# A change to a kernel

A Trainium2 kernel in Tile. Each change is traced through the code before it is run; then its result is given, and at the end why.

## The inputs

From the reference program:

~~~python
D_MODEL = 1024
BATCH = 1
SEQ = 512
DEPTH = 2
HEAD_DIM = 64
BLOCK = 128
A_HEADS = 8
A_PATTERNS = ((128, 1), (512, 4), (2048, 16))
A_WIDTH = A_HEADS * HEAD_DIM
B_HEADS = 4
B_QK_DIM = HEAD_DIM
B_V_DIM = 2 * HEAD_DIM
B_WIDTH = B_HEADS * B_V_DIM
C_HEADS = 8
C_Q_RANK = 768
C_KV_RANK = 256
C_NOPE = 64
C_ROPE = 32
C_V = 64
C_WIDTH = C_HEADS * C_V
ROPE_THETA = 10000.0
REL_BUCKETS = 32
REL_MAX_DIST = 2048
IN_SIZES = (A_WIDTH, A_WIDTH, A_WIDTH,
            2 * B_HEADS * B_QK_DIM, 2 * B_HEADS * B_QK_DIM, B_WIDTH,
            C_Q_RANK, C_KV_RANK, C_ROPE)
D_IN = 3 * A_WIDTH + 4 * B_HEADS * B_QK_DIM + B_WIDTH + C_Q_RANK + C_KV_RANK + C_ROPE
N_BRANCH = 3
FFN_HIDDEN = -(-8 * D_MODEL // (3 * 256)) * 256
EPS = 1e-6
NEG = -1e30
kernel_name = 'hybrid_gated_dilated_diff_mla_block'
_drawn_inputs = setup_inputs
def setup_inputs(seed: int = 0) -> dict:
    key = jax.random.key(seed)
    ks = jax.random.split(key, 24)
    f32 = jnp.float32
    def nrm(k, shape, scale):
        return jax.random.normal(k, shape, f32) * scale
    def gain(k, shape):
        return 1.0 + 0.05 * jax.random.normal(k, shape, f32)
    return {
        'x': nrm(ks[0], (BATCH, SEQ, D_MODEL), 1.0),
        'rel_bias_table': nrm(ks[1], (REL_BUCKETS, A_HEADS + B_HEADS), 0.5),
        'ln_mix_g': gain(ks[2], (DEPTH, D_MODEL)),
        'w_in': nrm(ks[3], (DEPTH, D_MODEL, D_IN), D_MODEL ** -0.5),
        'lambda_q1': nrm(ks[4], (DEPTH, B_QK_DIM), 0.1),
        'lambda_k1': nrm(ks[5], (DEPTH, B_QK_DIM), 0.1),
        'lambda_q2': nrm(ks[6], (DEPTH, B_QK_DIM), 0.1),
        'lambda_k2': nrm(ks[7], (DEPTH, B_QK_DIM), 0.1),
        'diff_subln_g': gain(ks[8], (DEPTH, B_V_DIM)),
        'mla_q_norm_g': gain(ks[9], (DEPTH, C_Q_RANK)),
        'w_uq': nrm(ks[10], (DEPTH, C_Q_RANK, C_HEADS * (C_NOPE + C_ROPE)), C_Q_RANK ** -0.5),
        'mla_kv_norm_g': gain(ks[11], (DEPTH, C_KV_RANK)),
        'w_ukv': nrm(ks[12], (DEPTH, C_KV_RANK, C_HEADS * (C_NOPE + C_V)), C_KV_RANK ** -0.5),
        'w_gate': nrm(ks[13], (DEPTH, D_MODEL, N_BRANCH * D_MODEL), D_MODEL ** -0.5),
        'b_gate': nrm(ks[14], (DEPTH, N_BRANCH * D_MODEL), 0.1),
        'w_br_a': nrm(ks[15], (DEPTH, A_WIDTH, D_MODEL), A_WIDTH ** -0.5),
        'w_br_b': nrm(ks[16], (DEPTH, B_WIDTH, D_MODEL), B_WIDTH ** -0.5),
        'w_br_c': nrm(ks[17], (DEPTH, C_WIDTH, D_MODEL), C_WIDTH ** -0.5),
        'w_o': nrm(ks[18], (DEPTH, D_MODEL, D_MODEL), D_MODEL ** -0.5),
        'ln_ffn_g': gain(ks[19], (DEPTH, D_MODEL)),
        'w_ffn_gate': nrm(ks[20], (DEPTH, D_MODEL, FFN_HIDDEN), D_MODEL ** -0.5),
        'w_ffn_up': nrm(ks[21], (DEPTH, D_MODEL, FFN_HIDDEN), D_MODEL ** -0.5),
        'w_ffn_down': nrm(ks[22], (DEPTH, FFN_HIDDEN, D_MODEL), FFN_HIDDEN ** -0.5),
        'final_norm_g': gain(ks[23], (D_MODEL,)),
    }
def setup_inputs(seed=0):
    import zlib
    import numpy as np
    out = dict(_drawn_inputs(seed))
    spreads = {}
    factors = {'mla_q_norm_g': 8.0, 'mla_kv_norm_g': 5.442}
    for name, (base, spread) in spreads.items():
        noise = np.random.default_rng([zlib.crc32(name.encode()), seed]).standard_normal(out[name].shape)
        drawn = base * np.exp(spread * noise) if base else spread * noise
        out[name] = __import__('jax').numpy.asarray(drawn.astype(out[name].dtype))
    for name, factor in factors.items():
        out[name] = (out[name] * factor).astype(out[name].dtype)
    return out
~~~

## The kernel

This version passes the check below.

~~~python
import math
from collections import deque
import numpy as np
import concourse.bass as bass
import concourse.tile as tile
from concourse import mybir
F32 = mybir.dt.float32
F32R = mybir.dt.float32r
AF = mybir.ActivationFunctionType
ALU = mybir.AluOpType
PSUM = bass.MemoryType.PSUM
DRAM = bass.MemoryType.DRAM
D = 1024
S = 512
P = 128
NT = 4
KD = 8
DEPTH = 2
FF = 2816
NF = 22
HD = 64
AH, BH, CH = 8, 4, 8
CQ, CKV, CR = 768, 256, 32
EPS = 1e-6
BIG = 1e30
NSLOT = 83
DEPTH_OF_THREADS = 3
CROWD = 4.0
EARLY = -0.2
LATE = 0.3
NEAR = (8, 4, 2)
FAR = (12, 9, 8)
OFF_QA, OFF_KA, OFF_VA = 0, 512, 1024
OFF_QB, OFF_KB, OFF_VB = 1536, 2048, 2560
OFF_CQ, OFF_CKV = 3072, 3840
NORM_ROWS = {"ln_mix_g": DEPTH, "ln_ffn_g": DEPTH}
WEIGHTS = ["w_in", "w_uq", "w_ukv", "w_gate", "w_br_a", "w_br_b", "w_br_c", "w_o",
           "w_ffn_gate", "w_ffn_up", "w_ffn_down"]
def shape_constants():
    d = np.arange(S)
    lr = np.log(np.maximum(d, 1).astype(np.float32) / np.float32(16)) / np.float32(math.log(2048 / 16))
    bucket = np.where(d < 16, d, np.minimum(16 + (lr * np.float32(16)).astype(np.int32), 31))
    j = np.arange(640)
    dist = 511 - j
    dc = np.clip(dist, 0, 511)
    onehot = np.zeros((32, 640), np.float32)
    onehot[bucket[dc], j] = 1.0
    mult = ((dist >= 0) & (dist <= 128)).astype(np.int64) + (dist % 4 == 0) + (dist % 16 == 0)
    lnm = np.where((dist >= 0) & (mult > 0), np.log(np.maximum(mult, 1)), -BIG).astype(np.float32)
    caus = np.where(dist >= 0, 0.0, -BIG).astype(np.float32)
    ustat = np.concatenate([np.tile(lnm, (AH, 1)), np.tile(caus, (BH, 1))], 0).astype(np.float32)
    inv = np.float32(10000.0) ** (-np.arange(0, CR, 2, dtype=np.float32) / np.float32(CR))
    ang = np.arange(S, dtype=np.float32)[:, None] * inv[None, :]
    cos = np.cos(ang).reshape(NT, P, 16).transpose(1, 0, 2)
    sin = np.sin(ang).reshape(NT, P, 16).transpose(1, 0, 2)
    rope = np.concatenate([cos, cos, -sin, sin], axis=2).astype(np.float32)
    pk = 384 + np.arange(P)[:, None] - np.arange(S)[None, :]
    cstrip = np.where(pk >= 0, 0.0, -BIG).astype(np.float32)
    return {
        "c_onehot": onehot,
        "c_ustat": ustat,
        "c_rope": np.ascontiguousarray(rope.reshape(P, NT * 64)),
        "c_strip": cstrip,
        "c_ident": np.eye(P, dtype=np.float32),
    }
def rng(a, n):
    return np.arange(a, a + n)
class Job:
    def __init__(self, units, body, ready=None):
        self.units, self.body, self.ready = units, body, ready
        self.base = None
class Clock:
    HOP = 0.18
    def __init__(self):
        self.free = {e: 0.0 for e in ("tensor", "vector", "scalar", "gpsimd", "sync", "dma")}
        self.written, self.read = {}, {}
    def cost(self, eng, op, out, rest):
        n = out.free_size()
        psum = any(a.space == PSUM for a in [out] + rest)
        if eng == "tensor":
            return max(0.107, n / 2400)
        if eng == "scalar":
            return ((172 if psum else 224) + n) / 1400
        if eng == "vector":
            fast = op in ("tensor_scalar", "tensor_copy") and not psum
            return ((120 if psum else 58) + n * (4 if op == "reciprocal" else 0.5 if fast else 1)) / 960
        return 0.15 + n * (0.0023 if op == "tensor_tensor" else 0.001)
    def note(self, eng, op, out, rest, extra):
        free = self.free
        if op == "dma_start":
            at = max(free[eng], *(self.read.get(out.name, (0.0,))[:1]))
            free[eng] = at + (1.0 if eng == "gpsimd" else 0.45)
            free["dma"] = max(free["dma"], free[eng]) + out.nbytes() / 360e3
            self.written[out.name] = (free["dma"] + 1.5, "dma")
            return
        at = free[eng]
        for a in rest:
            t, e = self.written.get(a.name, (0.0, eng))
            at = max(at, t + (self.HOP if e != eng else 0.0))
        for a in [out] + extra:
            for seen in (self.written, self.read):
                t, e = seen.get(a.name, (0.0, eng))
                at = max(at, t + (self.HOP if e != eng else 0.0))
        end = at + self.cost(eng, op, out, rest)
        free[eng] = end
        for a in rest:
            if self.read.get(a.name, (0.0, eng))[0] <= end:
                self.read[a.name] = (end, eng)
        for a in [out] + extra:
            self.written[a.name] = (end, eng)
    def last(self, tile):
        return max(self.written.get(tile.name, (0.0,))[0], self.read.get(tile.name, (0.0,))[0])
    def ready(self, tiles):
        return max([self.written.get(t.name, (0.0,))[0] for t in tiles], default=0.0)
class Engine:
    def __init__(self, clock, name, eng):
        self.clock, self.name, self.eng = clock, name, eng
    def __getattr__(self, op):
        f = getattr(self.eng, op)
        def call(*args, **kw):
            aps = [a for a in list(args) + list(kw.values()) if isinstance(a, bass.AP)]
            extra = []
            if op == "tensor_tensor_reduce":
                extra = [aps.pop()]
            if "accum_out" in kw:
                extra = [kw["accum_out"]]
                aps = [a for a in aps if a is not kw["accum_out"]]
            self.clock.note(self.name, op, aps[0], aps[1:], extra)
            return f(*args, **kw)
        return call
class Core:
    def __init__(self, nc, clock):
        for e in ("tensor", "vector", "scalar", "gpsimd", "sync"):
            setattr(self, e, Engine(clock, e, getattr(nc, e)))
class Kernel:
    def __init__(self, tc, ap):
        self.clock = Clock()
        self.tc, self.nc, self.ap = tc, Core(tc.nc, self.clock), ap
        self.ring, self.dring = deque(), deque()
        self.uid = 0
        self.units = []
        self.w_off = 0
        self.layout = []
        self.raw, self.hi, self.lo = {}, {}, {}
        self.pd = self.ph = self.pl = 0
        self.look = NEAR
    def slot(self, dt=F32):
        self.uid += 1
        return self.slots.tile([P, 512], dt, name=f"s{self.uid}", tag="s")
    def small(self, cols, n="m"):
        self.uid += 1
        return self.sm.tile([P, cols], F32, name=f"{n}{self.uid}", tag="sm")
    def ringed(self, ring, pool, n):
        self.uid += 1
        t = pool.tile([P, 512], F32, name=f"{n}{self.uid}", tag=n)
        if len(ring) == 4:
            self.clock.read[t.name] = (self.clock.last(ring.popleft()), "ring")
        ring.append(t)
        return t
    def bank(self):
        return self.ringed(self.dring, self.pdense, "d")
    def abank(self):
        return self.ringed(self.ring, self.patt, "a")
    def abank_at(self):
        return self.clock.last(self.ring[0]) if len(self.ring) == 4 else 0.0
    def add_job(self, units, body, ready=None):
        j = Job(units, body, ready)
        j.base = len(self.units)
        self.units += units
        return j
    def _dma(self, i):
        blocks = self.units[i]
        cols = sum(len(b[3]) for b in blocks)
        t = self.slot(F32)
        off = self.w_off
        self.w_off += P * cols
        self.layout.append(blocks)
        src = self.ap["weights"][off:off + P * cols].rearrange("(p c) -> p c", p=P)
        self.nc.sync.dma_start(t[:, :cols], src)
        self.raw[i] = (t, cols)
    def _hi(self, i):
        t, cols = self.raw[i]
        h = self.slot(F32R)
        self.nc.scalar.copy(h[:, :cols], t[:, :cols])
        self.hi[i] = h
    def _lo(self, i):
        t, cols = self.raw.pop(i)
        l = self.slot(F32R)
        self.nc.vector.tensor_tensor(l[:, :cols], t[:, :cols], self.hi[i][:, :cols], op=ALU.subtract)
        self.lo[i] = l
    def load_ahead(self, n):
        while self.pd < n:
            self._dma(self.pd)
            self.pd += 1
    def prep(self, n):
        while self.ph < n:
            self._hi(self.ph)
            self.ph += 1
        while self.pl < n:
            self._lo(self.pl)
            self.pl += 1
    def ahead(self, i, most=2):
        n = len(self.units)
        ld, lh, ll = self.look
        self.load_ahead(min(n, i + 1 + ld))
        end = min(n, i + 1 + lh, max(i + 1, self.ph + most))
        while self.ph < end:
            self._hi(self.ph)
            self.ph += 1
        end = min(n, i + 1 + ll, max(i + 1, self.pl + most))
        while self.pl < end:
            self._lo(self.pl)
            self.pl += 1
    def done(self, i):
        del self.hi[i], self.lo[i]
    def mm3(self, out, ah, al, bh, bl, first, last):
        mm = self.nc.tensor.matmul
        mm(out, ah, bh, start=first, stop=False)
        mm(out, ah, bl, start=False, stop=False)
        mm(out, al, bh, start=False, stop=last)
    def t_job(self, tiles, per_unit=4, halves=False, ready=None):
        blocks = [(t, kb) for t in range(len(tiles)) for kb in range(len(tiles[t][2]))]
        chunks = [blocks[i:i + per_unit] for i in range(0, len(blocks), per_unit)]
        units = [[(tiles[t][0], tiles[t][1], tiles[t][2][kb], tiles[t][3]) for t, kb in c] for c in chunks]
        def body(j):
            ps = None
            for u, c in enumerate(chunks):
                self.ahead(j.base + u)
                h, l = self.hi[j.base + u], self.lo[j.base + u]
                for o, (t, kb) in enumerate(c):
                    rhs = tiles[t][4]()
                    nk = len(tiles[t][2])
                    if kb == 0:
                        ps = self.bank()
                    cs = slice(o * P, o * P + P)
                    rh, rl = rhs[kb]
                    self.mm3(ps, h[:, cs], l[:, cs], rh, rl, kb == 0, kb == nk - 1)
                    if kb == nk - 1:
                        tiles[t][5](ps)
                    if o % 2 and o < len(c) - 1:
                        yield
                self.done(j.base + u)
                yield
        def body_halves(j):
            nu = len(chunks)
            self.ahead(j.base + nu - 1, 0)
            banks = [self.bank() for _ in tiles]
            for half in range(2):
                ms = slice(half * 256, half * 256 + 256)
                for u, c in enumerate(chunks):
                    self.ahead(j.base + nu - 1, 1)
                    h, l = self.hi[j.base + u], self.lo[j.base + u]
                    for o, (t, kb) in enumerate(c):
                        rhs = tiles[t][4]()
                        nk = len(tiles[t][2])
                        cs = slice(o * P, o * P + P)
                        rh, rl = rhs[kb]
                        self.mm3(banks[t][:, ms], h[:, cs], l[:, cs], rh[:, ms], rl[:, ms], kb == 0, kb == nk - 1)
                        if half and kb == nk - 1:
                            tiles[t][5](banks[t])
                    if half:
                        self.done(j.base + u)
                    yield
        return self.add_job(units, body_halves if halves else body, ready)
    def n_job(self, wname, layer, ks, cols, lhs, evac, groups=None, ready=None):
        w = len(cols)
        units = [[(wname, layer, k, cols)] for k in ks]
        groups = groups or [1] * len(ks)
        def body(j):
            ps = None
            k0 = 0
            for g in groups:
                for tb in range(NT):
                    if g > 1 or tb == 0:
                        self.ahead(j.base + k0 + g - 1, 3)
                    if k0 == 0:
                        if ps is None:
                            ps = [None] * NT
                        ps[tb] = self.bank()
                    for kb in range(k0, k0 + g):
                        h, l = self.hi[j.base + kb], self.lo[j.base + kb]
                        ah, al = lhs(kb, tb)
                        o = ps[tb][:, :w]
                        mm = self.nc.tensor.matmul
                        mm(o, ah, h[:, :w], start=kb == 0, stop=False)
                        mm(o, ah, l[:, :w], start=False, stop=False)
                        mm(o, al, h[:, :w], start=False, stop=kb == len(ks) - 1)
                        if g > 1 and kb == k0 + g // 2 - 1:
                            yield
                    if k0 + g == len(ks):
                        evac(tb, ps[tb])
                    if g > 1 or tb == 1:
                        yield
                for kb in range(k0, k0 + g):
                    self.done(j.base + kb)
                k0 += g
                if g == 1:
                    yield
        return self.add_job(units, body, ready)
    def dense(self, jobs):
        for j in jobs:
            yield from j.body(j)
    def weave(self, threads, jobs):
        clock, free = self.clock, self.clock.free
        waiting = deque(threads)
        active = []
        jobs = deque(jobs)
        step = None
        while True:
            while waiting and sum(w for _, w, _ in active) + waiting[0][1] <= DEPTH_OF_THREADS:
                gen, w = waiting.popleft()
                active.append([gen, w, next(gen)])
            now = free["tensor"]
            crowded = max(free["vector"], free["scalar"]) > now + CROWD
            best = None
            for th in active:
                at = th[2]()
                if at is not None and (best is None or at < best[0]):
                    if at <= now + EARLY:
                        best = (at, th)
                        break
                    best = (at, th)
            late = 0.0
            if step is None:
                late = None
                if jobs:
                    late = jobs[0].ready() if jobs[0].ready else 0.0
                    if late is not None and len(self.dring) == 4:
                        late = max(late, clock.last(self.dring[0]))
            blocked = late is None
            if best and ((best[0] <= now + EARLY and not crowded) or blocked
                         or (late > now + LATE and best[0] < late)):
                th = best[1]
                th[2] = next(th[0], None)
                if th[2] is None:
                    active.remove(th)
                continue
            if blocked:
                assert not active and not waiting and not jobs, "no piece can be issued"
                return
            if step is None:
                j = jobs.popleft()
                step = j.body(j)
            if next(step, "end") == "end":
                step = None
    def split(self, hi, lo, src, scale=None):
        if scale is None:
            self.nc.scalar.copy(hi, src)
            self.nc.vector.tensor_tensor(lo, src, hi, op=ALU.subtract)
        else:
            self.nc.scalar.activation(hi, src, AF.Copy, scale=scale)
            self.nc.vector.scalar_tensor_tensor(lo, src, scale, hi.bitcast(F32), op0=ALU.mult, op1=ALU.subtract)
    def split_new(self, src, scale=None, rows=P, cols=512):
        hi, lo = self.slot(F32R), self.slot(F32R)
        self.split(hi[:rows, :cols], lo[:rows, :cols], src, scale)
        return hi, lo
    def rstd(self, parts):
        nc = self.nc
        r = self.small(2)
        if len(parts) == 2:
            nc.gpsimd.tensor_scalar(r[:, 0:1], parts[0], parts[1], EPS, op0=ALU.add, op1=ALU.add)
        else:
            nc.gpsimd.tensor_scalar(r[:, 0:1], parts[0], EPS, None, op0=ALU.add)
        nc.gpsimd.tensor_tensor(r[:, 1:2], r[:, 0:1], self.mhalf, op=ALU.pow)
        return r[:, 1:2]
    def sumsq(self, src, out, n):
        self.nc.scalar.activation(self.junk[:, :src.shape[-1]], src, AF.Square, scale=n ** -0.5, accum_out=out)
    def bcast_row(self, dst, row, eng=None):
        (eng or self.nc.sync).dma_start(dst, bass.AP(tensor=row.tensor, offset=row.offset, ap=[[0, P]] + list(row.ap)[-1:]))
    def load_g(self, name, l, eng=None):
        g = [self.slot(F32), self.slot(F32)]
        for hf in range(2):
            self.bcast_row(g[hf], self.ap[name][l, hf * 512:hf * 512 + 512], eng)
        return g
    def norm_block(self, x, ss, g):
        nc = self.nc
        r = self.rstd([ss[:, 0:1], ss[:, 1:2]])
        out = []
        for hf in range(2):
            o = self.slot(F32)
            nc.vector.scalar_tensor_tensor(o, x[hf], r, g[hf], op0=ALU.mult, op1=ALU.mult)
            out.append(o)
        return out
    def norm_transpose(self, xn, tb, hT):
        nc = self.nc
        for hf in range(2):
            b = self.abank()
            for c in range(4):
                nc.tensor.transpose(b[:, c * P:c * P + P], xn[hf][:, c * P:c * P + P], self.ident)
            o = slice(tb * P, tb * P + P)
            hi, lo = hT[hf]
            self.split(hi[:, :, o], lo[:, :, o], b.rearrange("p (c q) -> p c q", c=4))
    def new_hT(self):
        self.uid += 1
        res = []
        for hf in range(2):
            res.append(tuple(self.hp.tile([P, 4, 512], F32R, name=f"h{self.uid}_{hf}_{i}", tag="h") for i in range(2)))
        return res
    def chunks(self, hT):
        return [(hT[c // 4][0][:, c % 4, :], hT[c // 4][1][:, c % 4, :]) for c in range(KD)]
def build(tc, ap):
    nc = tc.nc
    K = Kernel(tc, ap)
    with (
        tc.manual_schedule(),
        tc.tile_pool(name="slots", bufs=NSLOT) as K.slots,
        tc.tile_pool(name="hp", bufs=4) as K.hp,
        tc.tile_pool(name="sm", bufs=40) as K.sm,
        tc.tile_pool(name="const", bufs=1) as K.cp,
        tc.tile_pool(name="pd", bufs=4, space=PSUM) as K.pdense,
        tc.tile_pool(name="pa", bufs=4, space=PSUM) as K.patt,
        tc.tile_pool(name="dr", bufs=1, space=DRAM) as K.dram,
    ):
        program(K)
    return K.layout
def program(K):
    nc, ap = K.nc, K.ap
    ident = K.cp.tile([P, P], F32, name="ident")
    K.ident = ident
    K.junk = K.cp.tile([P, 512], F32, name="junk")
    K.mhalf = K.cp.tile([P, 1], F32, name="mhalf")
    nc.gpsimd.memset(K.mhalf, -0.5)
    rope = K.cp.tile([P, NT, 64], F32, name="rope")
    cstrip = K.cp.tile([P, 512], F32, name="cstrip")
    u_dram = K.dram.tile([AH + BH, 640], F32, name="u_dram")
    u_rep = K.dram.tile([AH + BH, P, 640], F32, name="u_rep")
    x_dram = K.dram.tile([S, D], F32, name="x_dram")
    lam = K.cp.tile([P, DEPTH], F32, name="lam")
    nlam = K.cp.tile([P, DEPTH], F32, name="nlam")
    bgate = K.cp.tile([P, DEPTH, 24], F32, name="bgate")
    gsub = K.cp.tile([P, DEPTH, P], F32, name="gsub")
    state, C, plan = {}, dict(rope=rope, cstrip=cstrip, lam=lam, nlam=nlam, bgate=bgate, gsub=gsub, x_dram=x_dram), []
    def strip(head):
        t = K.slot(F32)
        row = u_rep[head]
        nc.sync.dma_start(t, bass.AP(tensor=row.tensor, offset=row.offset + 127, ap=[[639, P], [1, 512]]))
        return t
    for l in range(DEPTH):
        layer(K, l, plan, state, strip, C)
    bias_in = (K.slot(F32), [K.slot(F32) for _ in range(2)], [K.slot(F32) for _ in range(2)])
    nc.gpsimd.dma_start(bias_in[0][:32, :AH + BH], ap["rel_bias_table"])
    for hf in range(2):
        cs = slice(hf * 320, hf * 320 + 320)
        nc.gpsimd.dma_start(bias_in[1][hf][:32, :320], ap["c_onehot"][:, cs])
    for hf in range(2):
        cs = slice(hf * 320, hf * 320 + 320)
        nc.gpsimd.dma_start(bias_in[2][hf][:AH + BH, :320], ap["c_ustat"][:, cs])
    x = [[K.slot(F32) for _ in range(2)] for _ in range(NT)]
    for tb in range(NT):
        for hf in range(2):
            nc.sync.dma_start(x[tb][hf], ap["x"][tb * P:tb * P + P, hf * 512:hf * 512 + 512])
        if tb == 0:
            nc.sync.dma_start(ident, ap["c_ident"])
            g = K.load_g("ln_mix_g", 0, nc.scalar)
        K.load_ahead((2, 5, 8, 8)[tb])
    state.update(x=x, ss=[K.small(2) for _ in range(NT)])
    lv = [K.slot(F32), K.slot(F32)]
    def load_small():
        nc.gpsimd.dma_start(rope, ap["c_rope"].rearrange("p (t c) -> p t c", t=NT))
        nc.gpsimd.dma_start(cstrip, ap["c_strip"])
        nc.gpsimd.dma_start(bgate, ap["b_gate"].rearrange("p (l c) -> p l c", l=DEPTH))
        for l in range(DEPTH):
            K.bcast_row(gsub[:, l, :], ap["diff_subln_g"][l], nc.gpsimd)
            for i, n in enumerate(("lambda_q1", "lambda_k1", "lambda_q2", "lambda_k2")):
                K.bcast_row(lv[l][:, i * 64:i * 64 + 64], ap[n][l], nc.gpsimd)
    def setup_small():
        nc.gpsimd.tensor_scalar(bgate, bgate, 0.5, None, op0=ALU.mult)
        dots = K.small(4)
        for l in range(DEPTH):
            for i in range(2):
                nc.vector.tensor_tensor_reduce(
                    K.junk[:, :64], lv[l][:, i * 128:i * 128 + 64], lv[l][:, i * 128 + 64:i * 128 + 128],
                    1.0, 0.0, ALU.mult, ALU.add, dots[:, 2 * l + i:2 * l + i + 1])
        ex = K.small(4)
        nc.scalar.activation(ex, dots, AF.Exp)
        for l in range(DEPTH):
            li = 0.8 - 0.6 * math.exp(-0.3 * l)
            nc.vector.scalar_tensor_tensor(lam[:, l:l + 1], ex[:, 2 * l:2 * l + 1], li, ex[:, 2 * l + 1:2 * l + 2],
                                           op0=ALU.add, op1=ALU.subtract)
            nc.vector.tensor_scalar(nlam[:, l:l + 1], lam[:, l:l + 1], -1.0, None, op0=ALU.mult)
            nc.vector.tensor_scalar(gsub[:, l, :], gsub[:, l, :], 1.0 - li, None, op0=ALU.mult)
    def setup_bias():
        tab, oh, us = bias_in
        banks, out = [], []
        for hf in range(2):
            banks.append(K.abank())
            nc.tensor.matmul(banks[hf][:AH + BH, :320], tab[:32, :AH + BH], oh[hf][:32, :320], start=True, stop=True)
        yield
        for hf in range(2):
            out.append(K.slot(F32))
            nc.vector.tensor_tensor(out[hf][:AH + BH, :320], banks[hf][:AH + BH, :320], us[hf][:AH + BH, :320],
                                    op=ALU.add)
        yield
        for hf in range(2):
            nc.gpsimd.dma_start(u_dram[:, hf * 320:hf * 320 + 320], out[hf][:AH + BH, :320])
        for a, b in ((0, 2), (2, 6), (6, AH + BH)):
            row = u_dram[a]
            nc.gpsimd.dma_start(u_rep[a:b], bass.AP(tensor=row.tensor, offset=row.offset,
                                                    ap=[[640, b - a], [0, P], [1, 640]]))
        yield
    C.update(setup_small=setup_small, setup_bias=setup_bias, load_small=load_small, g0=g, small_tiles=lv + [bgate, gsub])
    for step in plan:
        step()
def layer(K, l, plan, state, strip, C):
    nc, ap = K.nc, K.ap
    rope, cstrip, lam, nlam, bgate, gsub, x_dram = (C[n] for n in (
        "rope", "cstrip", "lam", "nlam", "bgate", "gsub", "x_dram"))
    V = {}
    def norm1_stats(tb):
        for hf in range(2):
            K.sumsq(state["x"][tb][hf], state["ss"][tb][:, hf:hf + 1], D)
        state["xn", tb] = K.norm_block(state["x"][tb], state["ss"][tb], state["g"])
    def h():
        return state["h"]
    def tcol(pair, kb, tb):
        hi, lo = pair[kb]
        return hi[:, tb * P:tb * P + P], lo[:, tb * P:tb * P + P]
    def hblk(kb, tb):
        return tcol(state["h"], kb, tb)
    def v_evac(key, heads, hd):
        res = [None] * NT
        def evac(tb, ps):
            hh = heads // 2
            res[tb] = [K.slot(F32R) for _ in range(2)]
            if tb == NT - 1:
                V[key] = res
            vs = [t.rearrange("p (h i c) -> p h i c", h=hh, i=2) for t in res[tb]]
            src = [ps[:, hf * 256:hf * 256 + 256].rearrange("p (h c) -> p h c", h=hh) for hf in range(2)]
            for v, p in zip(vs, src):
                nc.scalar.copy(v[:, :, 0, :], p)
            for v, p in zip(vs, src):
                nc.vector.tensor_tensor(v[:, :, 1, :], p, v[:, :, 0, :], op=ALU.subtract)
        return evac
    def q_tile(key, off, m):
        def evac(ps):
            q = [K.slot(F32R) for _ in range(2)]
            for i in range(2):
                a = slice(i * 64, i * 64 + 64)
                nc.scalar.activation(q[i][a], ps[a], AF.Copy, scale=0.125)
            for i in range(2):
                a, b = slice(i * 64, i * 64 + 64), slice(64 - i * 64, 128 - i * 64)
                nc.vector.scalar_tensor_tensor(q[i][b], ps[a], 0.125, q[i][a].bitcast(F32),
                                               op0=ALU.mult, op1=ALU.subtract)
            V[key, m] = q
        return ("w_in", l, range(KD), rng(off + m * P, P), h, evac)
    def k_tile(key, off, m):
        def evac(ps):
            k = [K.slot(F32R) for _ in range(4)]
            for i in range(2):
                a = slice(i * 64, i * 64 + 64)
                nc.scalar.copy(k[i][a], ps[a])
            for i in range(2):
                a, b = slice(i * 64, i * 64 + 64), slice(64 - i * 64, 128 - i * 64)
                nc.vector.tensor_tensor(k[2 + i][a], ps[a], k[i][a], op=ALU.subtract)
                nc.gpsimd.tensor_scalar(k[i][b], k[i][a].bitcast(F32), 1.0, 1.0, op0=ALU.mult, op1=ALU.mult)
            for i in range(2):
                a, b = slice(i * 64, i * 64 + 64), slice(64 - i * 64, 128 - i * 64)
                nc.gpsimd.tensor_scalar(k[2 + i][b], k[2 + i][a].bitcast(F32), 1.0, 1.0, op0=ALU.mult, op1=ALU.mult)
            V[key, m] = k
        return ("w_in", l, range(KD), rng(off + m * P, P), h, evac)
    def qk_stacked(q, k, i):
        def mm(out, qs, n):
            nc.tensor.matmul(out, q[i][:, qs], k[i][:, :n], start=True, stop=False)
            nc.tensor.matmul(out, q[i][:, qs], k[2 + i][:, :n], start=False, stop=True)
        return mm
    def qk_plain(q, k, rows):
        def mm(out, qs, n):
            K.mm3(out, q[0][rows, qs], q[1][rows, qs], k[0][rows, :n], k[1][rows, :n], True, True)
        return mm
    def qk_jobs(offq, offk, nq, nk, ms):
        return [K.t_job([q_tile(nq, offq, m), k_tile(nk, offk, m)]) for m in ms]
    def when(keys, tiles, banks=0):
        def at():
            if any(k not in V for k in keys):
                return None
            t = K.clock.ready(tiles())
            return max(t, K.abank_at()) if banks else t
        return at
    def score_block(mm, bias, qb, mx, sums):
        n = P * (qb + 1)
        b = K.abank()
        mm(b[:, :n], slice(qb * P, qb * P + P), n)
        t = K.slot(F32)
        nc.vector.tensor_tensor_reduce(t[:, :n], b[:, :n], bias[:, 512 - n:512], -1.0, 3e38,
                                       ALU.add, ALU.min, mx[:, qb:qb + 1])
        nc.scalar.activation(t[:, :n], t[:, :n], AF.Exp, bias=mx[:, qb:qb + 1], scale=-1.0,
                             accum_out=sums[:, qb:qb + 1])
        return t
    def scale_rows(ps, r):
        for qb in range(NT):
            n = P * (qb + 1)
            nc.gpsimd.tensor_scalar(ps[qb][:, :n], ps[qb][:, :n], r[:, qb:qb + 1], 1.0, op0=ALU.mult, op1=ALU.mult)
    def transposed(ps):
        pt = {}
        for kbs in ((0,), (1, 3), (2,)):
            yield when((), lambda: ps, 1)
            b = K.abank()
            at = {}
            o = 0
            for kb in kbs:
                at[kb] = o
                for qb in range(kb, NT):
                    nc.tensor.transpose(b[:, o:o + P], ps[qb][:, kb * P:kb * P + P], K.ident)
                    o += P
            hi, lo = K.split_new(b[:, :o], cols=o)
            for kb in kbs:
                n = S - kb * P
                pt[kb] = (hi[:, at[kb]:at[kb] + n], lo[:, at[kb]:at[kb] + n])
        return pt
    def rows_of(hd):
        return slice((hd % 2) * 64, (hd % 2) * 64 + 64)
    def head(hd, start, vkey, ykey, y):
        mm, ins, bias = yield from start(hd)
        ps, sums, mx = [], K.small(4), K.small(4)
        for qb in range(NT):
            yield when((), lambda: ins + [bias], 1)
            ps.append(score_block(mm, bias, qb, mx, sums))
        V["seen", ykey] = V.get(("seen", ykey), 0) + 1
        del mm, ins, bias
        yield when((), lambda: [sums])
        r = K.small(4)
        nc.vector.reciprocal(r, sums)
        scale_rows(ps, r)
        pt = yield from transposed(ps)
        del ps
        yield when((vkey,), lambda: [t for kb in range(NT) for t in pt[kb]] + [t for v in V[vkey] for t in v], 1)
        b = K.abank()
        for i in range(2):
            for kb in range(NT):
                v = V[vkey][kb][hd // 4][:, (hd % 4) * P:(hd % 4) * P + P]
                nc.tensor.matmul(b[:, kb * P:], v, pt[kb][i], start=i == 0 and kb == 0, stop=i == 1 and kb == NT - 1)
        t = K.slot(F32)
        m = hd // 2
        if ("part", ykey, m) not in V:
            V["part", ykey, m] = K.slot(F32)
            both = False
        else:
            both = True
        nc.scalar.copy(t[:64], b[64:128])
        nc.vector.tensor_tensor(V["part", ykey, m][rows_of(hd)], b[0:64], t[:64], op=ALU.add)
        if both:
            y[m] = K.split_new(V.pop(("part", ykey, m)))
            if len(y) == 4:
                V[ykey] = y
    def start_a(hd):
        bias = strip(hd)
        m = hd // 2
        yield when((("qa", m), ("ka", m)), lambda: V["qa", m] + V["ka", m] + [bias], 1)
        q, k = V["qa", m], V["ka", m]
        return qk_stacked(q, k, hd % 2), q + k, bias
    def low_rank_evac(key, gi, w):
        def evac(tb, ps):
            t = K.slot(F32)
            nc.scalar.copy(t[:, :w], ps[:, :w])
            V[key, tb, gi] = t
        return evac
    def low_rank_q():
        g = [K.slot(F32), K.slot(F32)]
        for gi in range(2):
            K.bcast_row(g[gi][:, :384], ap["mla_q_norm_g"][l, gi * 384:gi * 384 + 384])
        ts = []
        for tb in range(NT):
            yield when((("cq", tb, 0), ("cq", tb, 1)), lambda: [V["cq", tb, gi] for gi in range(2)])
            t = [V.pop(("cq", tb, gi)) for gi in range(2)]
            ss = K.small(2)
            for gi in range(2):
                K.sumsq(t[gi][:, :384], ss[:, gi:gi + 1], CQ)
            yield when((), lambda: [ss])
            r = K.rstd([ss[:, 0:1], ss[:, 1:2]])
            yield when((), lambda: [r] + g)
            for gi in range(2):
                nc.vector.scalar_tensor_tensor(t[gi][:, :384], t[gi][:, :384], r, g[gi][:, :384],
                                               op0=ALU.mult, op1=ALU.mult)
            ts.append(t)
        for c in range(6):
            yield when((), lambda: [t[c // 3] for t in ts], 1)
            b = K.abank()
            o = (c % 3) * P
            for tb in range(NT):
                nc.tensor.transpose(b[:, tb * P:tb * P + P], ts[tb][c // 3][:, o:o + P], K.ident)
            V["cqT", c] = K.split_new(b)
    def low_rank_kv():
        g = K.slot(F32)
        K.bcast_row(g[:, :CKV], ap["mla_kv_norm_g"][l])
        kr = K.slot(F32).rearrange("p (t c) -> p t c", t=NT)
        tmp = K.slot(F32).rearrange("p (t c) -> p t c", t=NT)
        ts = []
        for tb in range(NT):
            yield when((("ckv", tb, 0),), lambda: [V["ckv", tb, 0]])
            t = V.pop(("ckv", tb, 0))
            ss = K.small(1)
            K.sumsq(t[:, :CKV], ss, CKV)
            x = t[:, CKV:CKV + CR]
            nc.vector.tensor_tensor(kr[:, tb, :32], x, rope[:, tb, 0:32], op=ALU.mult)
            nc.vector.tensor_tensor(tmp[:, tb, 0:16], x[:, 16:32], rope[:, tb, 32:48], op=ALU.mult)
            nc.vector.tensor_tensor(tmp[:, tb, 16:32], x[:, 0:16], rope[:, tb, 48:64], op=ALU.mult)
            nc.vector.tensor_tensor(kr[:, tb, :32], kr[:, tb, :32], tmp[:, tb, :32], op=ALU.add)
            yield when((), lambda: [ss])
            r = K.rstd([ss])
            yield when((), lambda: [r, g])
            nc.vector.scalar_tensor_tensor(t[:, :CKV], t[:, :CKV], r, g[:, :CKV], op0=ALU.mult, op1=ALU.mult)
            ts.append(t)
        yield when((), lambda: [kr], 1)
        b = K.abank()
        for tb in range(NT):
            nc.tensor.transpose(b[:32, tb * P:tb * P + P], kr[:, tb, :32], K.ident)
        hi, lo = K.slot(F32R), K.slot(F32R)
        K.split(hi[64:96], lo[64:96], b[:32])
        V["krT"] = (hi, lo)
        for c in range(2):
            yield when((), lambda: ts, 1)
            b = K.abank()
            for tb in range(NT):
                nc.tensor.transpose(b[:, tb * P:tb * P + P], ts[tb][:, c * P:c * P + P], K.ident)
            V["ckvT", c] = K.split_new(b)
    def cqT(kb, tb):
        hi, lo = V["cqT", kb]
        return hi[:, tb * P:tb * P + P], lo[:, tb * P:tb * P + P]
    def uq_evac(gi):
        def evac(tb, ps):
            t = K.slot(F32)
            nc.scalar.copy(t[:, :384], ps[:, :384])
            q = t[:, :384].rearrange("p (h c) -> p h c", h=4)
            tmp = K.slot(F32)
            t1 = tmp[:, 0:128].rearrange("p (h c) -> p h c", h=4)
            t2 = tmp[:, 128:256].rearrange("p (h c) -> p h c", h=4)
            def cs(a, b):
                return rope[:, tb, a:b].unsqueeze(1).to_broadcast([P, 4, b - a])
            nc.gpsimd.tensor_tensor(t1, q[:, :, 64:96], cs(0, 32), op=ALU.mult)
            nc.gpsimd.tensor_tensor(t2[:, :, 0:16], q[:, :, 80:96], cs(32, 48), op=ALU.mult)
            nc.gpsimd.tensor_tensor(t2[:, :, 16:32], q[:, :, 64:80], cs(48, 64), op=ALU.mult)
            nc.gpsimd.tensor_tensor(q[:, :, 64:96], t1, t2, op=ALU.add)
            V["qc", tb, gi] = t
        return evac
    def ckvT_rhs():
        return [V["ckvT", 0], V["ckvT", 1]]
    def ckvT(kb, tb):
        return tcol(ckvT_rhs(), kb, tb)
    def kn_tile(m):
        cols = np.concatenate([rng((2 * m + i) * P, 64) for i in range(2)])
        def evac(ps):
            ks = [(K.slot(F32R), K.slot(F32R)) for _ in range(2)]
            for i in range(2):
                nc.scalar.copy(ks[i][0][0:64], ps[i * 64:i * 64 + 64])
                for part in range(2):
                    nc.gpsimd.tensor_scalar(ks[i][part][64:96], V["krT"][part][64:96].bitcast(F32), 1.0, 1.0,
                                            op0=ALU.mult, op1=ALU.mult)
            for i in range(2):
                hi, lo = ks[i]
                nc.vector.tensor_tensor(lo[0:64], ps[i * 64:i * 64 + 64], hi[0:64], op=ALU.subtract)
                V["kT", 2 * m + i] = ks[i]
        return ("w_ukv", l, range(2), cols, ckvT_rhs, evac)
    def start_c(hd):
        gi, o = hd // 4, (hd % 4) * 96
        yield when([("qc", tb, gi) for tb in range(NT)], lambda: [V["qc", tb, gi] for tb in range(NT)], 1)
        b = K.abank()
        for tb in range(NT):
            nc.tensor.transpose(b[:96, tb * P:tb * P + P], V["qc", tb, gi][:, o:o + 96], K.ident)
        q = K.split_new(b[:96], 96 ** -0.5, rows=96)
        yield when((("kT", hd),), lambda: list(q) + list(V["kT", hd]), 1)
        k = V.pop(("kT", hd))
        return qk_plain(q, k, slice(0, 96)), list(q) + list(k), cstrip
    def head_b(hd, y):
        bias = strip(AH + hd)
        yield when((("qb", hd), ("kb", hd)), lambda: V["qb", hd] + V["kb", hd] + [bias], 1)
        q, k = V["qb", hd], V["kb", hd]
        pr = []
        for i in range(2):
            ps, sums, mx = [], K.small(4), K.small(4)
            mm = qk_stacked(q, k, i)
            for qb in range(NT):
                if i or qb:
                    yield when((), lambda: q + k, 1)
                ps.append(score_block(mm, bias, qb, mx, sums))
            pr.append((ps, sums))
        del q, k, bias, mm
        (ps, s1), (ps2, s2) = pr
        del pr
        yield when((), lambda: [s1, s2])
        r = K.small(8)
        nc.vector.reciprocal(r[:, 0:4], s1)
        nc.vector.reciprocal(r[:, 4:8], s2)
        nc.vector.tensor_scalar(r[:, 4:8], r[:, 4:8], nlam[:, l:l + 1], None, op0=ALU.mult)
        scale_rows(ps, r)
        for qb in range(NT):
            yield when((), lambda: [ps[qb]])
            n = P * (qb + 1)
            nc.vector.scalar_tensor_tensor(ps[qb][:, :n], ps2[qb][:, :n], r[:, 4 + qb:5 + qb], ps[qb][:, :n],
                                           op0=ALU.mult, op1=ALU.add)
        del ps2
        pt = yield from transposed(ps)
        del ps
        o, tmp = K.slot(F32), K.slot(F32)
        for half in range(2):
            yield when(("vb",), lambda: [t for kb in range(NT) for t in pt[kb]] + [t for v in V["vb"] for t in v], 1)
            b = K.abank()
            for qi in range(2):
                qb = half * 2 + qi
                cs = qi * 256
                for kb in range(qb + 1):
                    v = V["vb"][kb][hd // 2][:, (hd % 2) * 256:(hd % 2) * 256 + 256]
                    cols = slice((qb - kb) * P, (qb - kb) * P + P)
                    nc.tensor.matmul(b[:, cs:cs + 256], pt[kb][0][:, cols], v, start=kb == 0, stop=False)
                    nc.tensor.matmul(b[:, cs:cs + P], pt[kb][1][:, cols], v[:, :P], start=False, stop=kb == qb)
            bb = b.rearrange("p (q i c) -> p q i c", q=2, i=2)
            hs = slice(half * 256, half * 256 + 256)
            t2 = tmp[:, hs].rearrange("p (q c) -> p q c", q=2)
            nc.scalar.copy(t2, bb[:, :, 1, :])
            nc.vector.tensor_tensor(o[:, hs].rearrange("p (q c) -> p q c", q=2), bb[:, :, 0, :], t2, op=ALU.add)
        del pt
        yield when((), lambda: [o])
        ss, r = K.small(4), K.small(8)
        for qb in range(NT):
            K.sumsq(o[:, qb * P:qb * P + P], ss[:, qb:qb + 1], P)
        yield when((), lambda: [ss])
        nc.gpsimd.tensor_scalar(r[:, 0:4], ss, EPS, None, op0=ALU.add)
        nc.gpsimd.tensor_tensor(r[:, 4:8], r[:, 0:4], K.mhalf.to_broadcast([P, 4]), op=ALU.pow)
        yield when((), lambda: [r])
        for qb in range(NT):
            t = o[:, qb * P:qb * P + P]
            nc.vector.scalar_tensor_tensor(t, t, r[:, 4 + qb:5 + qb], gsub[:, l, :], op0=ALU.mult, op1=ALU.mult)
        yield when((), lambda: [o], 1)
        b = K.abank()
        for qb in range(NT):
            nc.tensor.transpose(b[:, qb * P:qb * P + P], o[:, qb * P:qb * P + P], K.ident)
        y[hd] = K.split_new(b)
        if len(y) == 4:
            V["yb"] = y
    BR = {"a": 0, "b": 1, "c": 2}
    order = ["a", "c", "b"]
    def gate_tile(br, m):
        c = BR[br] * KD + m
        def evac(ps):
            t = K.slot(F32)
            nc.scalar.activation(t, ps, AF.Tanh, bias=bgate[:, l, c:c + 1], scale=0.5)
            V["gate", br, m] = t
        return ("w_gate", l, range(KD), rng(BR[br] * D + m * P, P), h, evac)
    def br_tile(br, m):
        def evac(ps):
            t = V.pop(("gate", br, m))
            nc.vector.scalar_tensor_tensor(t, t, 1.0, ps, op0=ALU.add, op1=ALU.mult)
            if br != order[0]:
                nc.vector.tensor_tensor(t, t, V["acc", m], op=ALU.add)
            V["acc", m] = t
            if br == order[-1]:
                V["m"][m] = K.split_new(t, 0.5)
        return ("w_br_" + br, l, range(4), rng(m * P, P), lambda: V["y" + br], evac)
    def mblk(kb, tb):
        return tcol(V["m"], kb, tb)
    def residual_evac(hf, g_key):
        def evac(tb, ps):
            t = state["x"][tb][hf]
            nc.vector.tensor_tensor(t, ps, t, op=ALU.add)
            if hf == 0:
                state["ss"][tb] = K.small(2)
            K.sumsq(t, state["ss"][tb][:, hf:hf + 1], D)
            if hf == 1:
                state["xn", tb] = K.norm_block(state["x"][tb], state["ss"][tb], state["g"])
                if tb > 0:
                    after(tb - 1)
        return evac
    def after(tb):
        if tb == 0:
            state["hT"] = K.new_hT()
            state["h"] = K.chunks(state["hT"])
        K.norm_transpose(state.pop(("xn", tb)), tb, state["hT"])
    V["ff"], V["m"] = {}, {}
    def ffg_tile(m):
        def evac(ps):
            t = K.slot(F32)
            nc.scalar.activation(t, ps, AF.Silu)
            V["fg", m] = t
        return ("w_ffn_gate", l, range(KD), rng(m * P, P), h, evac)
    def ffu_tile(m):
        def evac(ps):
            t = V.pop(("fg", m))
            nc.vector.tensor_tensor(t, t, ps, op=ALU.mult)
            V["ff"][m] = K.split_new(t)
        return ("w_ffn_up", l, range(KD), rng(m * P, P), h, evac)
    def ffblk(kb, tb):
        return tcol(V["ff"], kb, tb)
    def final_evac(hf):
        def evac(tb, ps):
            t = state["x"][tb][hf]
            nc.vector.tensor_tensor(t, ps, t, op=ALU.add)
            if hf == 0:
                state["ss"][tb] = K.small(2)
            K.sumsq(t, state["ss"][tb][:, hf:hf + 1], D)
            if hf == 1:
                xn = K.norm_block(state["x"][tb], state["ss"][tb], state["g"])
                for i in range(2):
                    nc.sync.dma_start(ap["out"][tb * P:tb * P + P, i * 512:i * 512 + 512], xn[i])
        return evac
    def given(keys, tiles=lambda: []):
        return when(keys, tiles)
    def gate_job(br, m):
        return K.t_job([gate_tile(br, m)])
    def br_job(br, m):
        return K.t_job([br_tile(br, m)], ready=given((("y" + br),), lambda: [t for i in range(4) for t in V["y" + br][i]]))
    def kn_job(*ms):
        def ready():
            if V.get(("seen", "yc"), 0) < 2 * ms[0] - 3:
                return None
            return given((("krT"), ("ckvT", 0), ("ckvT", 1)), lambda: [t for c in range(2) for t in V["ckvT", c]])()
        return K.t_job([kn_tile(m) for m in ms], ready=ready)
    def uq_job(gi):
        return K.n_job("w_uq", l, range(6), rng(gi * 384, 384), cqT, uq_evac(gi),
                       ready=given([("cqT", c) for c in range(6)], lambda: [t for c in range(6) for t in V["cqT", c]]))
    def cq_job(gi):
        return K.n_job("w_in", l, range(KD), rng(OFF_CQ + gi * 384, 384), hblk, low_rank_evac("cq", gi, 384))
    vcols = np.concatenate([rng(i * P + 64, 64) for i in range(CH)])
    j_va = K.n_job("w_in", l, range(KD), rng(OFF_VA, 512), hblk, v_evac("va", AH, HD), groups=[8])
    j_qka0 = qk_jobs(OFF_QA, OFF_KA, "qa", "ka", [0])
    jobs = []
    jobs += qk_jobs(OFF_QA, OFF_KA, "qa", "ka", [1])
    jobs += [cq_job(0), cq_job(1)]
    jobs += qk_jobs(OFF_QA, OFF_KA, "qa", "ka", [2])
    jobs.append(K.n_job("w_in", l, range(KD), rng(OFF_CKV, CKV + CR), hblk, low_rank_evac("ckv", 0, CKV + CR)))
    jobs += qk_jobs(OFF_QA, OFF_KA, "qa", "ka", [3])
    jobs += [uq_job(0), uq_job(1)]
    jobs.append(K.n_job("w_ukv", l, range(2), vcols, ckvT, v_evac("vc", CH, HD),
                        ready=given((("ckvT", 0), ("ckvT", 1)), lambda: [t for c in range(2) for t in V["ckvT", c]])))
    jobs.append(kn_job(0, 1))
    jobs += [gate_job("a", m) for m in range(3)]
    for m in range(KD):
        jobs.append(br_job("a", m))
        if m + 3 < KD:
            jobs.append(gate_job("a", m + 3))
        if m == 2:
            jobs.append(kn_job(2))
        if m == 4:
            jobs.append(kn_job(3))
    jobs += qk_jobs(OFF_QB, OFF_KB, "qb", "kb", [0])
    jobs.append(K.n_job("w_in", l, range(KD), rng(OFF_VB, 512), hblk, v_evac("vb", BH, 2 * HD)))
    jobs += qk_jobs(OFF_QB, OFF_KB, "qb", "kb", [1])
    jobs += [gate_job("c", m) for m in range(3)]
    jobs += qk_jobs(OFF_QB, OFF_KB, "qb", "kb", [2])
    for m in range(KD):
        jobs.append(br_job("c", m))
        if m + 3 < KD:
            jobs.append(gate_job("c", m + 3))
        if m == 1:
            jobs += qk_jobs(OFF_QB, OFF_KB, "qb", "kb", [3])
    jobs += [gate_job("b", m) for m in range(4)]
    for m in range(KD):
        jobs.append(br_job("b", m))
        if m + 4 < KD:
            jobs.append(gate_job("b", m + 4))
    def reload():
        src = ap["x"] if l == 0 else x_dram
        state["x"] = [[None, None] for _ in range(NT)]
        state["g"] = K.load_g("ln_ffn_g", l)
        for tb in range(NT):
            yield when((), lambda: [])
            for hf in range(2):
                state["x"][tb][hf] = K.slot(F32)
                nc.sync.dma_start(state["x"][tb][hf], src[tb * P:tb * P + P, hf * 512:hf * 512 + 512])
    def small_setup():
        yield when((), lambda: C["small_tiles"])
        C["setup_small"]()
    j_wo = [K.n_job("w_o", l, range(KD), rng(0, 512), mblk, residual_evac(0, None)),
            K.n_job("w_o", l, range(KD), rng(512, 512), mblk, residual_evac(1, None), groups=[8])]
    j_ff0 = K.t_job([ffg_tile(0), ffu_tile(0), ffg_tile(1), ffu_tile(1)], halves=True)
    j_ff = [K.t_job([ffg_tile(m), ffu_tile(m)]) for m in range(2, NF)]
    last = l == DEPTH - 1
    ev = final_evac if last else (lambda hf: residual_evac(hf, None))
    j_dn = [K.n_job("w_ffn_down", l, range(NF), rng(0, 512), ffblk, ev(0)),
            K.n_job("w_ffn_down", l, range(NF), rng(512, 512), ffblk, ev(1), groups=[1] * 14 + [8])]
    def drain(jobs):
        for _ in K.dense(jobs):
            pass
    def run():
        if l == 0:
            state["g"] = C["g0"]
            va = K.dense([j_va])
            bias = C["setup_bias"]()
            next(bias)
            norm1_stats(0)
            after(0)
            next(bias)
            K.prep(2)
            norm1_stats(1)
            K.prep(5)
            norm1_stats(2)
            K.prep(8)
            next(va)
            after(1)
            norm1_stats(3)
            next(bias)
            next(va)
            next(va)
            after(2)
            C["load_small"]()
            next(va)
            next(va)
            after(3)
            for _ in va:
                pass
        else:
            va = K.dense([j_va])
            next(va)
            next(va)
            next(va)
            after(NT - 1)
            for _ in va:
                pass
        if l > 0:
            for tb in range(NT):
                for hf in range(2):
                    nc.scalar.dma_start(x_dram[tb * P:tb * P + P, hf * 512:hf * 512 + 512], state["x"][tb][hf])
        state["x"] = None
        drain(j_qka0)
        K.look = NEAR
        ya, yc, yb = {}, {}, {}
        threads = [(low_rank_q(), 0), (low_rank_kv(), 0)]
        if l == 0:
            threads.append((small_setup(), 0))
        threads += [(head(hd, start_a, "va", "ya", ya), 1) for hd in range(AH)]
        threads += [(head(hd, start_c, "vc", "yc", yc), 1) for hd in range(CH)]
        threads += [(head_b(hd, yb), 1.5) for hd in range(BH)]
        threads.append((reload(), 0.5))
        K.weave(threads, jobs)
        K.look = FAR
        drain(j_wo)
        ff0 = K.dense([j_ff0])
        for _ in range(6):
            next(ff0)
        after(NT - 1)
        for _ in ff0:
            pass
        drain(j_ff[:10])
        K.look = NEAR
        drain(j_ff[10:])
        if last:
            state["g"] = [K.slot(F32), K.slot(F32)]
            for hf in range(2):
                K.bcast_row(state["g"][hf], ap["final_norm_g"][hf * 512:hf * 512 + 512])
        else:
            state["g"] = K.load_g("ln_mix_g", l + 1)
        drain(j_dn[:1])
        K.look = FAR
        drain(j_dn[1:])
    plan.append(run)
_PLAIN = ["rel_bias_table", "ln_mix_g", "lambda_q1", "lambda_k1", "lambda_q2", "lambda_k2", "diff_subln_g",
          "mla_q_norm_g", "mla_kv_norm_g", "ln_ffn_g", "final_norm_g"]
def kernel(**inputs):
    import concourse.bacc as bacc
    from concourse.bass_utils import run_bass_kernel_spmd
    inp = {k: np.asarray(v) for k, v in inputs.items()}
    nc = bacc.Bacc("TRN2", target_bir_lowering=False, num_devices=1)
    arrays = {n: np.ascontiguousarray(inp[n]) for n in _PLAIN}
    arrays["x"] = np.ascontiguousarray(inp["x"].reshape(S, D))
    arrays["b_gate"] = np.ascontiguousarray(
        inp["b_gate"].reshape(DEPTH, 24, P).transpose(2, 0, 1).reshape(P, DEPTH * 24))
    arrays.update(shape_constants())
    total = sum(inp[n].size for n in WEIGHTS)
    ap = {}
    for n, a in arrays.items():
        ap[n] = nc.dram_tensor(f"in_{n}", a.shape, mybir.dt.from_np(a.dtype), kind="ExternalInput").ap()
    ap["weights"] = nc.dram_tensor("in_weights", (total,), F32, kind="ExternalInput").ap()
    ap["out"] = nc.dram_tensor("out_0", (S, D), F32, kind="ExternalOutput").ap()
    with tile.TileContext(nc) as tc:
        layout = build(tc, ap)
    packed = []
    for blocks in layout:
        packed.append(np.concatenate([inp[n][l, k * P:k * P + P][:, cols] for n, l, k, cols in blocks], axis=1).ravel())
    packed = np.concatenate(packed)
    assert packed.size == total
    data = {f"in_{n}": a for n, a in arrays.items()}
    data["in_weights"] = packed
    r = run_bass_kernel_spmd(nc, [data], core_ids=[0])
    return np.asarray(r.results[0]["out_0"]).reshape(1, S, D)
~~~

## The check

Each version is built for the chip and then run in the instruction-level simulator with its race detector on. The run must end, and the outputs must be finite and agree with the reference within bounds. A version can fail by a data race, a semaphore race, a deadlock, NaN or inf, wrong values, a read of memory that it has not written, or a refusal by the build. The simulator fills memory that was never written with NaN and refuses most reads of bytes that still belong to an earlier tile. Tile gives a tile its slot at its first write; tiles of one tag take their slots in the order in which the code first writes them, while other ready work may be reordered; a deadlock over slots is found when the kernel is built.

## Change 1, to the kernel above

~~~diff
--- before.py
+++ after.py
@@ -23,7 +23,7 @@
 CQ, CKV, CR = 768, 256, 32
 EPS = 1e-6
 BIG = 1e30
-NSLOT = 83
+NSLOT = 60
 DEPTH_OF_THREADS = 3
 CROWD = 4.0
 EARLY = -0.2
~~~

### Trace

1. The diff has one hunk: `NSLOT = 83` becomes `NSLOT = 60`. It sets `bufs` of the pool `slots`, whose tiles are all `[P, 512]` of 4 bytes under tag "s", 2 KiB per partition each. The pool shrinks from 166 KiB to 120 KiB per partition. No instruction, PSUM bank, semaphore line or index is edited.

2. Space: does anything overflow? The pool falls by 46 KiB and nothing else grows, against the roughly 208 KiB usable that the Trainium skill's SBUF page gives. The space question closes.

3. Issue order: does `NSLOT` steer it? `Clock`, `weave`, `ahead` and the `look` tuples never read it. The program therefore emits the same instructions and the same tile order as before; only the slots behind tag "s" change. The remaining question is how many of these tiles must be held together.

4. Long-lived tiles late in a layer. `ffu_tile` runs `V["ff"][m] = K.split_new(t)`, a hi and a lo tile for each m in 0..21: 44 tiles. They are read through `ffblk` by both jobs in `j_dn`, the second one being emitted after the whole first one, so none of the 44 has its last read before `j_dn[1]`.

5. The residual: `reload` writes `state["x"][tb][hf] = K.slot(F32)` for four blocks and two halves, 8 tiles. `residual_evac` updates them in place, and the down-projection's evacuation reads them again. That makes 52. Before `drain(j_dn[:1])`, `state["g"] = K.load_g("ln_mix_g", l + 1)` adds 2 tiles, read by `norm_block` only when `hf == 1`, in `j_dn[1]`. Held throughout `j_dn[0]`: 44 + 8 + 2 = 54. The hT tiles lie in pool `hp` and do not count.

6. Weights in `j_dn[0]`, with `K.look = NEAR`, which is (8, 4, 2). Each of its 22 units is one `[P, 512]` block. On a middle trip, unit i = 10, `ahead` emits the DMAs through unit 18, the hi copies through unit 14 and the lo subtractions through unit 12. In code order raw 18 and hi 14 come before lo 12. (An earlier `FAR` look can only have put more raw tiles ahead.)

7. Which of these cannot have been given back when lo 12 is first written? Raw 12..18 are read by their own `_lo`, and none of those has run: 7 tiles. Hi 12, 13 and 14 are read by `_lo` and by matmuls that also need the lo tile: 3 tiles. Lo 12 itself is 1. The sum is 54 + 7 + 3 + 1 = 65, above 60.

8. Could running ahead on the tensor engine relieve this? The matmuls of units 10 and 11 need no new slot and may finish, returning hi and lo of both. The 65 already leaves those four tiles out. Unit 12's matmul needs lo 12, which waits for a slot. Could lo 12 take its slot before raw 18? Tiles of one tag are first written in code order, so it cannot.

9. Could the 54 be freed meanwhile? An x tile gets its last access only in `j_dn[1]`; g is read there; the ff tiles are read again there. All of that follows unit 12's accumulation in the four banks. The wait closes on itself: a first write needs a slot, the slots are held until later reads, and those reads need that first write. In the old pool 65 fitted under 83 with 18 to spare, consistent with that version running.

10. First trip and last: at i = 0 the ordinary steady window already asks for raw 2..8, hi 2..4 and lo 2, the same 11 over 54. Near i = 21 the window shrinks against `len(self.units)` only if no further units exist; `j_dn[1]` follows, so it stays full. The shortage holds through the job and does not hang on timing.

11. Other places: the tail of `j_ff` has about 50 held tiles (42 ff and 8 x) plus the same window, at or above 60 already. The `weave` phase, with V tiles, scores, probabilities and y tiles, may be short earlier still; its exact peak is not needed, since it ends in the same kind of wait.

12. Could it show as stale reads instead? Slot reuse waits for the previous tile's accessors, so a smaller pool produces waits and no early overwrite; races and wrong values find no line to stand on. The forecast is a cycle over the slots of tag "s", certain in `j_dn[0]` at the latest and found when the kernel is built.

Verdict before the run: it deadlocks (chance of passing: 3 in 100).

### Result

The version deadlocked.

~~~text
DeadlockException: Deadlock detected!
Tile s1495_6002 (needed by I-6003, InstTensorCopy from kernel.py::129) is waiting for a slot of tag 's' of pool 'slots' (bufs=60); all of that tag's slots are held by s1219_4833, s1220_4834, s1221_4837, s1222_4839, s1223_4841, s1224_4843, s1225_4845, s1226_4847, s1227_4849, s1228_4851, s1352_5411, s1353_5412, s1366_5475, s1367_5476, s1380_5539, s1381_5540, s1394_5603, s1395_5604, s1408_5667, s1409_5668, s1414_5692, s1415_5693, s1420_5717, s1421_5718, s1426_5742, s1427_5743, s1445_5788, s1446_5790, s1451_5812, s1452_5814, s1453_5816, s1454_5818, s1455_5820, s1457_5836, s1458_5838, s1460_5854, s [cut]
If the tiles on a line above must be live at the same time, raise bufs= for their tag or give some of them another tag.
  line 1062, in kernel: with tile.TileContext(nc) as tc:
~~~

## Trying a fix

The message names hi copy `s1495` of `_hi`, short of a slot among 60. Printed holders are 2 g and 8 x tiles (`s1219` to `s1228`), the 16 `V["m"]` tiles (`s1352` to `s1427`), then weight tiles; the list is cut. Likely this is `j_wo[1]`: its eight-unit group under FAR wants 17 hi, 16 lo and 4 raw, and 26 + 37 = 63. `NSLOT = 60` set this off. Step 5's 54 held tiles remain a second shortage behind it, and the tail of `j_ff` a third. A repair must shrink the weight window: NEAR through `j_wo` and early `j_ff`, then a one-unit look through `j_dn`. That keeps 60, where moving tiles to another tag would spend the freed space.

~~~diff
--- before.py
+++ after.py
@@ -30,5 +30,5 @@
 LATE = 0.3
 NEAR = (8, 4, 2)
-FAR = (12, 9, 8)
+TIGHT = (1, 0, 0)
 OFF_QA, OFF_KA, OFF_VA = 0, 512, 1024
 OFF_QB, OFF_KB, OFF_VB = 1536, 2048, 2560
@@ -1021,5 +1021,4 @@
         threads.append((reload(), 0.5))
         K.weave(threads, jobs)
-        K.look = FAR
         drain(j_wo)
         ff0 = K.dense([j_ff0])
@@ -1030,5 +1029,5 @@
             pass
         drain(j_ff[:10])
-        K.look = NEAR
+        K.look = TIGHT
         drain(j_ff[10:])
         if last:
@@ -1039,5 +1038,4 @@
             state["g"] = K.load_g("ln_mix_g", l + 1)
         drain(j_dn[:1])
-        K.look = FAR
         drain(j_dn[1:])
     plan.append(run)
~~~

In code order `j_wo[1]` peaks at 26 + 28 weight tiles + 4 norm outputs = 58. `j_ff` at m = 21 needs 53 plus 3, and `j_dn[0]` 54 + 4 = 58. The last group of eight comes after 28 ff tiles are free. Weights keep their order and arithmetic. The message shows layer 0's `weave` getting through with 60; layer 1's was not reached, and its issue order may differ, which is the main risk. Chance of passing: 77 in 100.

The patched version passed the check.

The run confirms that 60 slots suffice for the patched version, layer 1's `weave` included; it was not run on a chip, and no hunk was tested alone. The patch cures the shortage and keeps the whole change, giving up read-ahead, also in layer 1's `j_va` and `j_qka0`. The message gives for `s1495` only a tensor copy at line 129, the `return f(*args, **kw)` of `Engine`; that it is a hi copy of `_hi` is read from the order of the tiles in the code. "26 + 37 = 63" is the full window; the stop comes earlier, while it fills. "must shrink the weight window" is too strong: more slots would do.

## Why change 1 failed

Rule, from the message: a tile's first write waits while every slot of its tag is held, and the build deadlocks when the reads that would release them stand behind that write. The group's weights and the `V["m"]` tiles are released only by the last row block's matmuls. In code order those follow `after(1)`, whose norm outputs are first written after the waiting tile. With 83 slots the same lines passed.

On a chip. The build stops while the instructions are being ordered, so no program exists and nothing reaches a chip.

The trace in hindsight. Right outcome, but the place worked out is not where the build stopped. Steps 5 to 10 locate the shortage in `j_dn[0]`; the message's tiles are those of `j_wo[1]`, and no ff pair exists yet. Step 9 decided the outcome: held tiles wait on reads behind a tile that needs a slot.

Step 11 looked for earlier shortage in `j_ff` and `weave` and passed over `j_wo` under `FAR`. Its doubt about `weave` is settled: in layer 0 every m tile exists at the stop, and the patched version passed through both layers with 60 slots.

The recount of 44 + 8 + 2 = 54, plus 7 raw, 3 hi and 1 lo, gives 65 as stated, above 60. The patched version cuts that window as well, so no run shows whether this later shortage alone would have stopped the build. Two details are false without changing the outcome. Step 9 puts an x tile's last access in `j_dn[1]`, but in layer 0 it is the later store to `x_dram`, which only lengthens the hold. Step 6's aside says that `FAR` can only put more raw tiles ahead, but `(12, 9, 8)` deepens hi and lo as well; the 40 units of `j_ff[10:]` under `NEAR` use that lead up before `j_dn[0]`.

To carry over. When a pool's `bufs` is cut, sum the live tiles at each phase, including the phase with the deepest prefetch setting and any job that keeps a whole group of weights, since the first shortage need not lie where the longest-lived tiles are.
